# A change to a kernel

A Trainium2 kernel in Tile. Each change is traced through the code before it is run; then its result is given, and at the end why.

## The inputs

From the reference program:

~~~python
D_MODEL = 1024
BATCH = 1
SEQ = 256
DEPTH = 2
N_EVEN = (DEPTH + 1) // 2
N_ODD = DEPTH // 2
ALPHA = (2.0 * DEPTH) ** 0.25
BETA = (8.0 * DEPTH) ** -0.25
LN_EPS = 1e-5
POOL_WINDOWS = (2, 4, 8, 16)
POOL_GROUPS = len(POOL_WINDOWS)
POOL_CH = D_MODEL // 8
POOL_WIDTH = POOL_GROUPS * POOL_CH
HEAD_DIM = 64
N_Q_HEADS = D_MODEL // 128
N_KV_HEADS = 2
Q_GROUP = N_Q_HEADS // N_KV_HEADS
ATTN_WIDTH = N_Q_HEADS * HEAD_DIM
KV_WIDTH = N_KV_HEADS * HEAD_DIM
WINDOW = 128
BLOCK = 128
EVEN_IN = POOL_WIDTH + ATTN_WIDTH + 2 * KV_WIDTH
EVEN_MIX = POOL_WIDTH + ATTN_WIDTH
CHUNK = 128
SG_WIDTH = D_MODEL
SG_GROUPS = 8
SG_CH = SG_WIDTH // SG_GROUPS
D_FF = ((8 * D_MODEL // 3 + 127) // 128) * 128
N_EXPERTS = 8
TOP_K = 2
D_FF_EXPERT = 7 * D_MODEL // 2
kernel_name = "hybrid_pool_swa_gmlp_moe_deepnorm_adaln"
_first_inputs = setup_inputs
_narrow_inputs = setup_inputs
~~~

The reference program's inputs, by name, type and shape:

~~~text
x: float32 [1, 256, 1024]
c: float32 [1, 1024]
ada_w: float32 [2, 1024, 6144]
ada_b: float32 [2, 6144]
ln_g: float32 [2, 2, 1024]
ln_b: float32 [2, 2, 1024]
ev_w_in: float32 [1, 1024, 1280]
ev_pool_w: float32 [1, 4, 128, 128]
ev_pool_scale: float32 [1, 512]
ev_sink: float32 [1, 8]
ev_w_out: float32 [1, 1024, 1024]
od_w_in: float32 [1, 1024, 2048]
od_sg_ln_g: float32 [1, 1024]
od_sg_ln_b: float32 [1, 1024]
od_w_s: float32 [1, 8, 128, 128]
od_b_s: float32 [1, 8, 128]
od_w_out: float32 [1, 1024, 1024]
ffn_w_gate: float32 [1, 1024, 2816]
ffn_w_up: float32 [1, 1024, 2816]
ffn_w_down: float32 [1, 2816, 1024]
moe_w_router: float32 [1, 1024, 8]
moe_w_gate: float32 [1, 8, 1024, 3584]
moe_w_up: float32 [1, 8, 1024, 3584]
moe_w_down: float32 [1, 8, 3584, 1024]
~~~

## The kernel

This version passes the check below. Parts that the changes do not touch are left out, as marked.

~~~python
import math
import concourse.bass as bass
from concourse import masks, mybir
F32 = mybir.dt.float32
F32R = mybir.dt.float32r
I32 = mybir.dt.int32
AF = mybir.ActivationFunctionType
ALU = mybir.AluOpType
AX = mybir.AxisListType
P = 128
D = 1024
KD = D // P
S = 256
NT = S // P
ALPHA = (2.0 * 2) ** 0.25
EPS = 1e-5
DFF = 2816
NFB = DFF // P
FE = 3584
NFE = FE // 512
NE = 8
# ... lines 22 to 27 stand in the diff
RAW = "raw"
def trunk(*args, **kw):
    from contextlib import ExitStack
    with ExitStack() as es:
        trunk_(es, *args, **kw)
def trunk_(es, tc, stream, experts, blocks, x, xT, c, columns, ada_w, ln_g, ln_b, ev_w_in, pool_w, ev_sink, ev_w_out,
          od_w_in, od_sg_ln_g, od_sg_ln_b, w_sT, od_b_s, od_w_out, ffn_w_gate, ffn_w_up, ffn_w_down, out):
    nc = tc.nc
    V, A, G, T = nc.vector, nc.scalar, nc.gpsimd, nc.tensor
    QB = QW = nc.sync
    PSUM = bass.MemoryType.PSUM
    from contextlib import ExitStack
    ENG = mybir.EngineType
    es.enter_context(tc.manual_schedule(engines={ENG.SP}))
    in_order = es.enter_context(ExitStack())
# ... lines 43 to 49 stand in the diff
    last8 = pool("last8", 1)
    last4 = pool("last4", 1)
    sml = pool("sml", 2)
    w_in0 = ev_w_in[0]
    w_out0 = ev_w_out[0]
    expert_of = {0: 0}
    def cols(w, c0, n, k0=0, nk=KD):
        return w[k0 * P:(k0 + nk) * P, c0:c0 + n].reshape(nk, P, n).transpose(1, 0, 2)
    def rows(w, r0, nr=2):
        return w[r0:r0 + nr * P, :].reshape(nr, P, -1).transpose(1, 0, 2)
    def block(at, k):
        if isinstance(at, tuple):
# ... lines 62 to 66 left out
    def stack(ws):
        import numpy as np
        return np.stack(ws, 1)
    def wtile(dt, name):
        return wp.tile([P, 1024], dt, tag="w", name=name)
    class Stream:
# ... lines 73 to 93 left out
        def add(self, src, what=None, n=2):
            k = src.shape[1] // n
            self.units.append(range(len(self.halves), len(self.halves) + n))
            for i in range(n):
                self.put(src[:, i * k:(i + 1) * k], what)
        def put(self, src, what):
            self.halves.append(what)
            self.src.append((len(blocks), src.shape[1]))
            blocks.append(src)
        def add_expert(self, r, halves, what=None):
            self.units.append(range(len(self.halves), len(self.halves) + len(halves)))
            for i, k in halves:
                self.halves.append(what)
                self.src.append(((r, i), k))
        def load(self, place=None):
            src = block(*self.src[self.loaded])
            if place is None:
                place = wtile(F32, "raw")
                self.live += 1
            else:
                self.guests.add(self.loaded)
            raw = place.rearrange("p (k n) -> p k n", k=src.shape[1])
# ... lines 116 to 129 left out
        def step(self):
# ... lines 131 to 165 left out
        def soon(self, n, fn):
            self.todo.append((self.beats + n, fn))
# ... lines 168 to 173 left out
        def get(self):
            unit = self.units[self.gets]
            self.gets += 1
            self.flush(self.AGE)
            for i in unit:
                while i not in self.parts:
                    self.step()
                part = self.parts.pop(i)
                self.ready -= 1
                self.prefetch()
                if self.halves[i] == RAW:
                    for kk in range(part.shape[1]):
                        yield part[:, kk, :]
                    self.live -= i not in self.guests
                else:
                    hi, lo = part
                    for kk in range(hi.shape[1]):
                        yield hi[:, kk, :], lo[:, kk, :]
                    self.live -= 2
                if self.eager:
                    self.fill()
                self.beat()
    st = Stream()
# ... lines 197 to 199 left out
    def add_ada(l, part, kks):
        if (l, part) not in mod:
            mod[l, part] = cst.tile([P, KD], F32, name=f"mod{l}{part}")
        def work(kk, raw):
            i = l * 48 + part * 8 + kk
            V.tensor_tensor_reduce(raw[:, 0, :], raw[:, 0, :], cond, 1.0, adab[:, i:i + 1], ALU.mult, ALU.add,
                                   accum_out=mod[l, part][:, kk:kk + 1])
            if part in (2, 5) and kk % 4 == 3:
                st.late.append((st.gets, lambda: gate(kk // 4)))
        def gate(n):
            if n == 0:
                gates[l, part] = t4.tile([P, D], F32, tag="gt", name="gt")
            ps = psum_a[0]()
            for k in range(4):
                T.matmul(ps[:, k * P:(k + 1) * P], lhsT=mod[l, part][:, n * 4 + k:n * 4 + k + 1].to_broadcast([P, P]),
                         rhs=ident, start=True, stop=True)
            A.activation(gates[l, part][:, n * 512:(n + 1) * 512], ps, AF.Copy)
        for kk in kks:
# ... lines 218 to 222 left out
    for kk in range(KD):
        add_ada(0, 0, (kk,))
        add_ada(0, 1, (kk,))
        st.add(stack([w[kk] for w in w_qp]), RAW, 1)
        if kk % 4 == 0:
            st.add(cols(w_in0, 1024, 256, kk, 4), RAW, 1)
    n_in = len(st.halves)
    add_ada(0, 2, range(KD))
    for kk in range(KD):
        st.add(rows(w_out0, kk * P, 1), RAW, 1)
# ... lines 233 to 237 left out
    for g in range(NFB // 2 + 1):
        if g < NFB // 2:
            for i, w in enumerate((ffn_w_gate, ffn_w_up)):
                st.add(cols(w[0], g * 256, 256), None if g else RAW)
                for _ in range(ADA[g]):
                    add_ada(*rest.pop(0))
        if g:
            st.add(rows(ffn_w_down[0], g * 256 - 256))
    st.phase_end()
    for nh in range(2):
        for k0 in (0, 4):
            st.add(cols(od_w_in[0], D + nh * 512, 512, k0, 4), None if nh else RAW)
    for j in range(4):
        st.add(cols(od_w_in[0], j * 256, 256))
    for j in range(4):
        st.add(rows(od_w_out[0], j * 256))
        add_ada(*rest.pop(0))
    assert not rest
    st.phase_end()
# ... lines 257 to 269 stand in the diff
                st.add_expert(r, unit, RAW)
        else:
            unit = [half for k in ks for half in k]
# ... lines 273 to 279 stand in the diff
        if i > 0:
            expert_units(2, steps[i - 1])
    expert_units(2, steps[-1])
    st.phase_end()
    def mm3(ps, l, r, start, stop):
        T.matmul(ps, lhsT=l[0], rhs=r[0], start=start, stop=False)
        T.matmul(ps, lhsT=l[0], rhs=r[1], start=False, stop=False)
        T.matmul(ps, lhsT=l[1], rhs=r[0], start=False, stop=stop)
    oh0 = cst.tile([P, NT, P], F32, name="oh0")
    upto = oh0[:, 1, :]
    ident = cst.tile([P, P], F32, name="ident")
    masks.make_identity(nc, ident)
    ones = cst.tile([P, P], F32, name="ones")
    V.memset(ones, 1.0)
    mhalf = cst.tile([P, 1], F32, name="mhalf")
    V.memset(mhalf, -0.5)
    def bcast_row(row_ap, tag):
        bt = t4.tile([P, D], F32, tag=tag, name=tag, bufs=1)
        QB.dma_start(bt, row_ap.to_broadcast([P, D]))
        return bt
    psum_a = [None]
    def fold(ml, part, l, j, name):
        st.ensure(ada_end[ml, part + 1])
        sh, sc = mod[ml, part], mod[ml, part + 1]
        sa = cst.tile([P, KD], F32, name=name + "sa")
        sb = cst.tile([P, KD], F32, name=name + "sb")
        V.tensor_tensor(sa, lncol(0, l, j), sc, op=ALU.mult)
        V.tensor_tensor(sb, lncol(1, l, j), sc, op=ALU.mult)
        V.tensor_tensor(sb, sb, sh, op=ALU.add)
# ... lines 309 to 316 left out
    def rstd_of(mv):
        ve = sml.tile([P, 1], F32, tag="ve", name="ve")
        V.tensor_scalar(ve, mv[:, 1:2], EPS, None, op0=ALU.add)
        rs = sml.tile([P, 1], F32, tag="rs", name="rs")
        G.tensor_tensor(rs, ve, mhalf, op=ALU.pow)
        return mv[:, 0:1], rs
    def at_once(stages):
        for _ in stages:
            pass
    def affine_rows(l, j):
        return bcast_row(ln_g[l, j:j + 1, :], "lng"), bcast_row(ln_b[l, j:j + 1, :], "lnb")
    def next_x(z, rows):
        gr, br = rows
        for t in range(NT):
            xt[t] = t4.tile([P, D], F32, tag="x", name="x")
            V.tensor_tensor(xt[t], z[t], gr, op=ALU.mult)
            yield 3
            V.tensor_tensor(xt[t], xt[t], br, op=ALU.add)
            yield 3
    def select(pos, e, base, oh, small=False):
        for t in range(NT):
            dst, src = oh[:, t, :], slot
            if small:
                dst = dst.rearrange("p (b n) -> p b n", b=2)
                src = slot[:, 0:PLACES].unsqueeze(1).to_broadcast([P, 2, PLACES])
            V.tensor_scalar(dst, src, float(base), pos[:, t, e:e + 1], op0=ALU.add, op1=ALU.is_equal)
        return oh
    xt = [t4.tile([P, D], F32, tag="x", name=f"x{t}") for t in range(NT)]
    with ExitStack() as ph:
        ppool = lambda name, bufs, **kw: ph.enter_context(tc.tile_pool(name=name, bufs=bufs, **kw))
        t8 = ppool("t8", 1)
        slots = [(t8, "c"), (last8, "d"), (t8, "a"), (t8, "b")]
# ... lines 349 to 365 left out
        psy = ppool("psy", 4, space=PSUM)
        psa = ppool("psa", 4, space=PSUM)
# ... lines 368 to 373 left out
        attn = t4.tile([P, 4, S], F32, tag="gt", name="attn")
# ... lines 375 to 396 left out
        V.tensor_scalar(one_plus, one_plus, 1.0, None, op0=ALU.add)
# ... lines 398 to 411 left out
        st.AHEAD, st.AGE = 0, 99
# ... lines 413 to 417 left out
        held = last4.tile([P, 8, P], F32, tag="r", name="held")
# ... lines 419 to 427 left out
        def in_rows(kk):
            first, last = kk == 0, kk == KD - 1
# ... lines 430 to 452 left out
        for kk in range(KD):
# ... lines 454 to 458 left out
        st.ROOM = 12
# ... lines 460 to 520 left out
            o = hp.tile([P, 8, 64], F32, tag="hf", name="o")
# ... lines 522 to 529 left out
        def out_proj(src):
            y = [[psy.tile([P, 512], F32, tag="y", name="y") for _ in range(2)] for _ in range(NT)]
            yield y
            def add(ks, ts=range(NT)):
# ... lines 534 to 542 left out
            ws = list(zip(range(4, 8), list(st.get()) + list(st.get())))
# ... lines 544 to 567 left out
        ws = []
# ... lines 569 to 580 left out
        for kk in range(1, 4):
# ... lines 582 to 586 left out
        for kk in range(4, KD):
# ... lines 588 to 593 left out
        def norm_modulate(y, gt, mods, hf, use, split=True):
            z = [t4.tile([P, D], F32, tag="z", name="z", bufs=2) for _ in range(NT)]
            sa, sb = mods
            def stats(t):
                s6 = sml.tile([P, 2, 6], F32, tag="s6", name="s6")
                for h in range(2):
                    sl = slice(h * 512, h * 512 + 512)
# ... lines 601 to 622 left out
            for h in range(2):
                sl = slice(h * 512, h * 512 + 512)
# ... lines 625 to 630 left out
            for h in range(2):
                sl = slice(h * 512, h * 512 + 512)
# ... lines 633 to 639 left out
            hh, hl = (big([P, KD, S], F32R, name=n) for n in ("hh", "hl"))
# ... lines 641 to 646 left out
        hf = t8.tile([P, KD, S], F32, tag="a", name="hf")
        ws = [list(st.get()) for _ in range(2)]
        def gu_tile(t):
            ps = psa.tile([P, 2, S], F32, tag="a", name="psgu")
            for k in range(KD):
                for i in range(2):
                    T.matmul(ps[:, i, :], lhsT=hf[:, k, t * P:(t + 1) * P], rhs=ws[i][k], start=k == 0 and i == 0,
                             stop=k == KD - 1 and i == 1)
            gus.append(ps)
        def gu_act(t, ps):
            A.activation(gu0[:, t, :], ps[:, 0, :], AF.Silu)
            V.tensor_tensor(gu0[:, t, :], gu0[:, t, :], ps[:, 1, :], op=ALU.mult)
        gus = []
        z, h = norm_modulate(y, gates[0, 2], folded, hf, gu_tile)
# ... lines 661 to 664 left out
        y = [[psy.tile([P, 512], F32, tag="y", name="y") for _ in range(2)] for _ in range(NT)]
        acts = [big([P, 2, 2, S], F32R, name="acts") for _ in range(2)]
        NG = NFB // 2
        def ffn_gu(g):
            pss = [psa.tile([P, 2, S], F32, tag="a", name="psgu") for _ in range(2)]
            sg = hp.tile([P, 2, S], F32, tag="hf", name="sg")
            for i in range(2):
                for k, w in enumerate(st.get()):
# ... lines 673 to 678 left out
                if i == 0:
                    A.activation(sg, pss[0], AF.Silu)
            V.tensor_tensor(sg, sg, pss[1], op=ALU.mult)
            hi_lo(acts[g % 2][:, 0], acts[g % 2][:, 1], sg)
        def gu_turned():
            ps = psa.tile([P, 2, S], F32, tag="a", name="psT")
            for t in range(NT):
                for b in range(2):
                    T.transpose(ps[:, b, t * P:(t + 1) * P], gu0[:, t, b * P:(b + 1) * P], ident)
            hi_lo(acts[0][:, 0], acts[0][:, 1], ps)
        def ffn_down(g):
            act = [(acts[g % 2][:, 0, b, :], acts[g % 2][:, 1, b, :]) for b in range(2)]
            for b, w in enumerate(st.get()):
# ... lines 692 to 695 left out
        def ffn_down_last():
            units = [(acts[g % 2][:, :, b], w) for g in (NG - 2, NG - 1) for b, w in enumerate(list(st.get()))]
            for t in range(NT):
                for i, (act, w) in enumerate(units):
# ... lines 700 to 702 left out
        for g in range(1, NG):
            ffn_gu(g)
            if g == 1:
                at_once(next_x(z, affine_rows(0, 0)))
                earlier = cst.tile([P, NE, NE], F32, name="earlier")
                G.iota(earlier, pattern=[[1, NE], [-1, NE]], base=0, channel_multiplier=0, allow_small_or_imprecise_dtypes=True)
                G.tensor_scalar(earlier, earlier, 0.0, None, op0=ALU.is_gt)
                G.iota(upto, pattern=[[1, P]], base=0, channel_multiplier=-1, allow_small_or_imprecise_dtypes=True)
                G.tensor_scalar(upto, upto, 0.0, None, op0=ALU.is_ge)
                slot = cst.tile([P, P], F32, name="slot")
                G.iota(slot, pattern=[[1, P]], base=0, channel_multiplier=0, allow_small_or_imprecise_dtypes=True)
# ... lines 714 to 719 stand in the diff
            else:
                ffn_down(g - 1)
        ffn_down_last()
        st.AHEAD = 0
        sa, sb = fold(1, 0, 0, 1, "m1")
        ps2 = []
        hf = t8.tile([P, KD, S], F32, tag="b", name="hf")
        ws = list(st.get()) + list(st.get())
        def v_half(t):
            ps2.append(psa.tile([P, 512], F32, tag="a", name="psv"))
            for k, w in enumerate(ws):
                T.matmul(ps2[t], lhsT=hf[:, k, t * P:(t + 1) * P], rhs=w, start=k == 0, stop=k == KD - 1)
        z, h = norm_modulate(y, gates[0, 5], (sa, sb), hf, v_half)
        st.AHEAD = 8
        st.ROOM = 10
        st.prefetch()
        at_once(next_x(z, affine_rows(0, 1)))
        st.AGE = 99
        sg = big([P, 2, D], F32, name="sg")
        sgg, sgb = sg[:, 0, :], sg[:, 1, :]
        QB.dma_start(sgg, od_sg_ln_g[0:1, :].to_broadcast([P, D]))
        QB.dma_start(sgb, od_sg_ln_b[0:1, :].to_broadcast([P, D]))
        wsT = last4.tile([P, 8, P], F32, tag="r", name="wsT")
        QW.dma_start(wsT, w_sT)
        vn = [t4.tile([P, D], F32, tag="z", name="vn") for _ in range(NT)]
        s6s = [sml.tile([P, 2, 6], F32, tag="s6", name="s6") for _ in range(NT)]
        for n in range(2):
            if n:
                ps2 = [psa.tile([P, 512], F32, tag="a", name="psv") for _ in range(NT)]
                for u in range(2):
                    for k, w in enumerate(st.get()):
# ... lines 751 to 753 left out
            for t in range(NT):
                A.activation(vn[t][:, n * 512:(n + 1) * 512], ps2[t], AF.Gelu_apprx_tanh)
                V.bn_stats(s6s[t][:, n, :], vn[t][:, n * 512:(n + 1) * 512])
        for t in range(NT):
# ... lines 758 to 760 left out
            V.tensor_scalar(vn[t], vn[t], mu, rs, op0=ALU.subtract, op1=ALU.mult)
            V.tensor_tensor(vn[t], vn[t], sgg, op=ALU.mult)
            V.tensor_tensor(vn[t], vn[t], sgb, op=ALU.add)
        uT = big([P, KD, S], F32, name="uT")
        for u in range(4):
            if u == 3:
                st.AHEAD = 4
            ps = psa.tile([P, 2, S], F32, tag="a", name="psu")
            for k, w in enumerate(st.get()):
# ... lines 770 to 772 left out
            A.activation(uT[:, u * 2:u * 2 + 2, :], ps, AF.Gelu_apprx_tanh)
        ph_ = big([P, KD, S], F32R, name="ph_")
        pl_ = big([P, KD, S], F32R, name="pl_")
        for g in range(0, 8, 2):
            ps = psa.tile([P, 2, NT, P], F32, tag="a", name="pssv")
            for i in range(2):
                T.matmul(ps[:, i], lhsT=ident[0:8, g + i:g + i + 1].to_broadcast([8, P]),
                         rhs=bs.unsqueeze(1).to_broadcast([8, NT, P]), start=i == 0, stop=False)
# ... lines 781 to 784 left out
            pf = hp.tile([P, 2, S], F32, tag="hf", name="pf")
            V.tensor_tensor(pf, uT[:, g:g + 2, :], ps.rearrange("p g t n -> p g (t n)"), op=ALU.mult)
            hi_lo(ph_[:, g:g + 2, :], pl_[:, g:g + 2, :], pf)
        st.AHEAD = 8
        rows10 = affine_rows(1, 0)
        proj = out_proj((ph_, pl_))
        st.ROOM = 10
        y = next(proj)
        for _ in range(4):
            next(proj)
        st.ends.pop(0)
        st.AHEAD = 3
        at_once(proj)
        last = [None]
        def last8_half(n):
            if n == 0:
                last[0] = last8.tile([P, 2, D], F32, tag="d", name="guests")
            return last[0][:, n, :]
        st.extra = [lambda: last4.tile([P, D], F32, tag="r", name="guest"), lambda: last8_half(0), lambda: last8_half(1),
                    lambda: t4.tile([P, D], F32, tag="x", name="guest"), lambda: t4.tile([P, D], F32, tag="x", name="guest")]
        st.guest(2)
        st.ROOM = 4
# ... lines 807 to 810 left out
        st.AHEAD = 0
        ws = []
# ... lines 813 to 816 left out
        def dense(u, t):
            for kk in range(u * 4, u * 4 + 4):
                T.matmul(pg0[t], lhsT=hT[:, kk, t * P:(t + 1) * P], rhs=ws[kk], start=kk == 0, stop=kk == KD - 1)
        def tile_there(t):
            if t == 0:
                ws.extend(st.get())
# ... lines 823 to 827 left out
        z, _ = norm_modulate(y, gates[1, 2], (sa, sb), hT, tile_there, split=False)
        st.guest(2)
        lg = cst.tile([P, NT, NE], F32, name="lg")
        V.tensor_copy(lg, pslg[:, 0:NT * NE].rearrange("p (t e) -> p t e", t=NT))
        mask = cst.tile([P, NT, NE], F32, name="mask")
        table = cst.tile([P, 6, NE], F32, name="table")
        posm, gate, counts = table[:, 0:2, :], table[:, 2:4, :], table[:, 4, :]
        V.tensor_copy(table[:, 5, :], slot[:, 0:NE])
        rank = cst.tile([P, NT, NE], F32, name="rank")
        for t in range(NT):
            oth = lg[:, t:t + 1, :].to_broadcast([P, NE, NE])
            own = lg[:, t, :].unsqueeze(2).to_broadcast([P, NE, NE])
            gtr = sml.tile([P, NE, NE], F32, tag="gtr", name="gtr", bufs=1)
            eq = sml.tile([P, NE, NE], F32, tag="eq", name="eq", bufs=1)
            V.tensor_tensor(gtr, oth, own, op=ALU.is_gt)
            V.tensor_tensor(eq, oth, own, op=ALU.is_equal)
            V.tensor_tensor(eq, eq, earlier, op=ALU.mult)
            V.tensor_tensor(gtr, gtr, eq, op=ALU.add)
            V.tensor_reduce(rank[:, t, :], gtr, op=ALU.add, axis=AX.X)
        V.tensor_scalar(mask, rank, 2.0, None, op0=ALU.is_lt)
        mx = sml.tile([P, NT], F32, tag="mx", name="mx")
        V.tensor_reduce(mx, lg, op=ALU.max, axis=AX.X)
        V.tensor_tensor(gate, lg, mx.unsqueeze(2).to_broadcast([P, NT, NE]), op=ALU.subtract)
        st.AHEAD = 4
        st.prefetch()
        A.activation(gate, gate, AF.Exp)
        ps = psa.tile([P, 512], F32, tag="a", name="pspos")
# ... lines 855 to 859 left out
        V.tensor_tensor(posm, mask, ps[:, 0:NT * NE].rearrange("p (t e) -> p t e", t=NT), op=ALU.mult)
        V.tensor_scalar(posm, posm, -1.0, None, op0=ALU.add)
        V.tensor_copy(counts, ps[:, 2 * NE:3 * NE])
        V.tensor_tensor(gate, gate, mask, op=ALU.mult)
        sm = sml.tile([P, NT], F32, tag="sme", name="sme")
        V.tensor_reduce(sm, gate, op=ALU.add, axis=AX.X)
        V.reciprocal(sm, sm)
        V.tensor_tensor(gate, gate, sm.unsqueeze(2).to_broadcast([P, NT, NE]), op=ALU.mult)
        select(posm, 0, 0, oh0)
        ws.extend(st.get())
# ... lines 870 to 872 left out
        g0 = t4.tile([P, NT, 512], F32, tag="gt", name="g0")
        for t in range(NT):
            A.activation(g0[:, t, :], pg0[t], AF.Copy)
    with ExitStack() as ph:
        ppool = lambda name, bufs, **kw: ph.enter_context(tc.tile_pool(name=name, bufs=bufs, **kw))
        mA = ppool("mA", 1)
        mB = ppool("mB", 1)
        ma = ppool("ma", 2)
        m2 = ppool("m2", 2)
        m1 = ppool("m1", 1)
        psa = ppool("psa2", 2, space=PSUM)
        psy = ppool("psy2", 2, space=PSUM)
        pst = ppool("pst2", 2, space=PSUM)
        yacc = xt
        def gather(oh, q, n=P):
            ps = pst.tile([P, 4, P], F32, tag="t", name="psg")
            for k in range(4):
                kk = q * 4 + k
                for t in range(NT):
                    T.matmul(ps[:, k, 0:n], lhsT=z[t][:, kk * P:(kk + 1) * P], rhs=oh[:, t, 0:n],
                             start=t == 0, stop=t == NT - 1)
            return ps[:, :, 0:n]
        def affine(dst, ps, q):
            for k in range(4):
                kk = q * 4 + k
                A.activation(dst[:, k, :], ps[:, k, :], AF.Identity, scale=sa[:, kk:kk + 1], bias=sb[:, kk:kk + 1])
        def expert_in(s, res):
            r = RANKS[s]
# ... lines 901 to 918 stand in the diff
                hf = m2.tile([P, 4, P], F32, tag="hf", name="hf")
                affine(hf, ps, q)
                yield 1
                A.activation(hh[:, sl, :], hf, AF.Copy)
                yield 1
                V.tensor_tensor(hl[:, sl, :], hf, hh[:, sl, :], op=ALU.subtract)
                yield 10
            if s == NE - 1:
                ungated, oh = oh, m1.tile([P, NT, P], F32, tag="oh", name="og", bufs=2)
# ... lines 928 to 938 stand in the diff
                st.soon(n, lambda: by_halves(stages))
        halves_of = [slice(b * PLACES, (b + 1) * PLACES) for b in range(2)]
        def up_gate(step, h, ps):
            s, fs = step
            if RANKS[s] not in SMALL:
                for u in range(2):
                    for k, w in enumerate(st.get()):
                        kk = u * 4 + k
                        mm3(ps, sl2(h, lambda a: a[:, kk, :]), w, kk == 0, kk == KD - 1)
                return
            ws = st.get()
            for kk in range(0, KD, 2):
                if len(fs) == 2:
                    w = [next(ws) for _ in range(4)]
                    pairs = [(w[k], w[2 + k]) for k in range(2)]
                else:
                    w = [next(ws) for _ in range(2)]
                    pairs = [(w[k][:, 0:S], w[k][:, S:2 * S]) for k in range(2)]
                for k, pair in enumerate(pairs):
                    for rows_, w in zip(halves_of, pair):
# ... lines 959 to 964 stand in the diff
            small = RANKS[s] in SMALL
            n = 2 if small and len(fs) == 1 else 4
            for k in range(n):
                T.transpose(ps[:, k, :], act[:, k * P:(k + 1) * P], ident)
            ah = ma.tile([P, 4, P], F32 if small else F32R, tag="ah", name="ah")
            al = None if small else ma.tile([P, 4, P], F32R, tag="al", name="al")
            res[:] = ah, al
            yield 1
            A.activation(ah[:, 0:n, :], ps[:, 0:n, :], AF.Copy)
            if not small:
# ... lines 975 to 981 stand in the diff
            elif small:
                ws = st.get()
                for kk in range(4):
                    pair = [next(ws) for _ in range(2)]
                    for n in range(2):
# ... lines 987 to 992 stand in the diff
                for u in range(2):
                    for k, w in enumerate(st.get()):
                        kk = u * 2 + k
                        for n in range(2):
                            mm3(y[n], sl2(aT, lambda a: a[:, kk, :]), sl2(w, lambda a: a[:, n * 512:(n + 1) * 512]),
# ... lines 998 to 1007 stand in the diff
        def expert_out(y, res):
# ... lines 1009 to 1014 stand in the diff
                V.tensor_tensor(yf[:, sl], y[n], gt[:, sl], op=ALU.mult)
                yield 1
# ... lines 1017 to 1033 stand in the diff
                    yield 1
        def load_raw(r, i, k):
            raw_units[0] += 1
            if raw_units[0] % 2:
                w2 = last8.tile([P, 2, D], F32, name="w2", tag="d")
                ws = [w2[:, i, :] for i in range(2)]
            else:
                ws = [mp.tile([P, D], F32, name="w2", tag="hl") for mp in (mA, mB)]
            raw = []
            for half, w in enumerate(ws):
                src = block((r, i + half), k)
                w = w.rearrange("p (k n) -> p k n", k=k)
                nc.sync.dma_start(w, src)
                raw += [w[:, j, :] for j in range(k)]
            return raw
        raw_units = [0]
        def overflow(r, base):
            oh = select(pos_by, r, base, m1.tile([P, NT, P], F32, tag="oh", name="oh", bufs=2))
# ... lines 1052 to 1058 stand in the diff
                    ps = psa.tile([P, 512], F32, tag="a", name="ps2")
                    for k0 in (0, 4):
                        r_ = load_raw(r, f * 12 + w * 4 + k0 // 2, 2)
# ... lines 1062 to 1068 stand in the diff
                for k in range(4):
                    T.transpose(ps[:, k, :], act[:, k * P:(k + 1) * P], ident)
                aT = m2.tile([P, 4, P], F32, tag="hf", name="aT2")
                A.copy(aT, ps)
                if f == NFE - 1:
                    for n in range(2):
                        r_ = load_raw(r, f * 12 + 8 + n * 2, 2)
                        for kk in range(4):
                            T.matmul(y[n], lhsT=aT[:, kk, :], rhs=r_[kk], start=False, stop=kk == 3)
                    continue
                for u in range(2):
                    r_ = load_raw(r, f * 12 + 8 + u * 2, 1)
                    for k in range(2):
                        kk = u * 2 + k
                        for n in range(2):
                            T.matmul(y[n], lhsT=aT[:, kk, :], rhs=r_[k][:, n * 512:(n + 1) * 512],
                                     start=f == 0 and kk == 0, stop=False)
            yf = mB.tile([P, D], F32, tag="hh", name="yf2")
            for n in range(2):
                sl = slice(n * 512, n * 512 + 512)
                V.tensor_tensor(yf[:, sl], y[n], gt[:, sl], op=ALU.mult)
            ps = pst.tile([P, 512], F32, tag="t", name="pso2")
            for t in range(NT):
                T.transpose(ps[:, t * P:(t + 1) * P], oh[:, t, :], ident)
            ohT = m1.tile([P, S], F32, tag="oh", name="ohT2", bufs=2)
            A.copy(ohT, ps[:, 0:S])
            at_once(scatter(r, ohT, (yf,)))
# ... lines 1096 to 1101 stand in the diff
        def sort():
            key = sml.tile([P, NE], F32, tag="key", name="key", bufs=1)
            V.tensor_copy(key, counts)
            V.memset(key[:, 0:1], -1.0)
            oth, own = key.unsqueeze(1).to_broadcast([P, NE, NE]), key.unsqueeze(2).to_broadcast([P, NE, NE])
            less = sml.tile([P, NE, NE], F32, tag="gtr", name="less", bufs=1)
            eq = sml.tile([P, NE, NE], F32, tag="eq", name="eq", bufs=1)
            V.tensor_tensor(less, oth, own, op=ALU.is_lt)
            V.tensor_tensor(eq, oth, own, op=ALU.is_equal)
            yield 1
            V.tensor_tensor(eq, eq, earlier, op=ALU.mult)
            V.tensor_tensor(less, less, eq, op=ALU.add)
            order = sml.tile([P, NE], F32, tag="order", name="order", bufs=1)
            V.tensor_reduce(order, less, op=ALU.add, axis=AX.X)
            yield 1
            V.tensor_tensor(eq, order.unsqueeze(1).to_broadcast([P, NE, NE]), slot[:, 0:NE].unsqueeze(2).to_broadcast([P, NE, NE]),
                            op=ALU.is_equal)
            for i in range(6):
                V.tensor_tensor(less, eq, table[:, i, :].unsqueeze(1).to_broadcast([P, NE, NE]), op=ALU.mult)
                V.tensor_reduce(by_rank[:, i, :], less, op=ALU.add, axis=AX.X)
                if i % 2:
                    yield 1
            over = sml.tile([1, NE + 1], F32, tag="over", name="over", bufs=1)
            V.tensor_tensor(over[:, 0:NE], by_rank[0:1, 4, :], places[0:1, :], op=ALU.subtract)
# ... lines 1126 to 1129 left out
        by_halves(sort())
        prev = None
        for i, step in enumerate(steps):
            s, fs = step
            final = i == len(steps) - 1
            if fs[0] == 0 and s > 0:
                cur = nxt
            if step == (0, (2,)):
                for r in range(1, NE):
                    expert_of[r] = nc.values_load(found[:, r:r + 1], engines=[ENG.SP], min_val=0, max_val=NE - 1)
            if (3 in fs) and s + 1 < NE:
                nxt = [None, None]
                by_halves(expert_in(s + 1, nxt))
# ... lines 1143 to 1148 stand in the diff
            if (s, fs[0]) == (3, 0):
# ... lines 1150 to 1172 stand in the diff
                    by_halves(expert_out(y, ys))
                    st.soon(10, lambda a=(RANKS[pstep[0]], pohT, ys): by_halves(scatter(*a)))
            prev = (step, aT, ohT)
        while st.todo:
            st.beat()
# ... lines 1178 to 1189 stand in the diff
            down_half(step, aT, y, n)
            V.tensor_tensor(yf[n], y[n], gt[:, halves[n]], op=ALU.mult)
        mus = [None] * NT
        def summed_up(t, n):
            ps = total[n][t]
            T.matmul(ps, lhsT=ohT[:, t * P:(t + 1) * P], rhs=yf[n], start=False, stop=True)
            V.bn_stats(s6[t][:, n, :], ps)
            if n == 1:
# ... lines 1198 to 1200 left out
                if t == 0:
                    G.tensor_scalar(nb, mu, -1.0, rs, op0=ALU.mult, op1=ALU.mult)
        nb = sml.tile([P, 1], F32, tag="nb", name="nb")
        for n in range(2):
            for t in range(NT):
                T.matmul(total[n][t], lhsT=ident, rhs=yacc[t][:, halves[n]], start=True, stop=False)
# ... lines 1207 to 1211 left out
        for t, (mu, rs) in enumerate(mus):
            for n in (1, 0):
                o = ma.tile([P, 512], F32, tag=("ah", "al")[n], name="o")
                src, dst = total[n][t], out[0, t * P:(t + 1) * P, halves[n]]
                if t == 0 and n == 1:
                    A.activation(o, src, AF.Identity, scale=rs, bias=nb)
                    G.tensor_tensor(o, o, lng[:, halves[n]], op=ALU.mult)
                    G.tensor_tensor(o, o, lnb[:, halves[n]], op=ALU.add)
                    A.dma_start(dst, o)
                else:
                    V.scalar_tensor_tensor(src, src, mu, lng[:, halves[n]], op0=ALU.subtract, op1=ALU.mult)
                    V.scalar_tensor_tensor(o, src, rs, lnb[:, halves[n]], op0=ALU.mult, op1=ALU.add)
# ... lines 1224 to 1227 left out
def kernel(**inputs):
# ... lines 1229 to 1234 left out
    for name in _SMALL:
        a = np.ascontiguousarray(inputs[name])
        arrays[f"in_{name}"] = a
        args[name] = nc.dram_tensor(f"in_{name}", a.shape, mybir.dt.from_np(a.dtype), kind="ExternalInput").ap()
    def laid_out(name, a):
        arrays[f"in_{name}"] = np.ascontiguousarray(a)
        args[name] = nc.dram_tensor(f"in_{name}", a.shape, F32, kind="ExternalInput").ap()
# ... lines 1242 to 1271 left out
~~~

## The check

Each version is built for the chip and then run in the instruction-level simulator with its race detector on. The run must end, and the outputs must be finite and agree with the reference within bounds. A version can fail by a data race, a semaphore race, a deadlock, NaN or inf, wrong values, a read of memory that it has not written, or a refusal by the build. The simulator fills memory that was never written with NaN and refuses most reads of bytes that still belong to an earlier tile. Tile gives a tile its slot at its first write; tiles of one tag take their slots in the order in which the code first writes them, while other ready work may be reordered; a deadlock over slots is found when the kernel is built.

## Change 1, to the kernel above

~~~diff
--- before.py
+++ after.py
@@ -22,6 +22,8 @@
 RANKS = (0, 1, 7, 6, 2, 5, 4, 3)
 SMALL = (1, 2, 3)
 PLACES = 64
+MIDDLE = (4, 5, 6, 7)
+MORE = 32
 EXPERT = 12 * NFE
 WINDOWS = (2, 4, 8, 16)
 BIG = 1e33
@@ -43,7 +45,7 @@
     engines = {ENG.DVE, ENG.PE, ENG.Activation, ENG.Pool}
     in_order.enter_context(tc.manual_schedule(engines=engines))
     pool = lambda name, bufs, **kw: es.enter_context(tc.tile_pool(name=name, bufs=bufs, **kw))
-    NW = 34
+    NW = 30
     wp = pool("wp", NW)
     cst = pool("cst", 1)
     t4 = pool("t4", 2)
@@ -257,13 +259,17 @@
     def expert_units(stage, step):
         s, fs = step
         r = RANKS[s]
+        if r in MIDDLE and stage < 2:
+            if stage == 0:
+                st.add_expert(r, [(f * 12 + w * 4 + u, 2) for u in range(4) for w in range(2) for f in fs], RAW)
+            return
         if stage < 2:
             ks, what = [[(f * 12 + stage * 4 + u, 2) for u in range(4)] for f in fs], None
         elif fs[-1] == NFE - 1:
             ks, what = [[(fs[0] * 12 + 8 + n * 2 + u, 2) for u in range(2)] for n in range(2)], None
         else:
             ks, what = [[(f * 12 + 8 + u, 1) for u in range(4)] for f in fs], None
-        if r in SMALL:
+        if r in SMALL or r in MIDDLE:
             if len(fs) == 2:
                 ks = [[half for pair in zip(*ks) for half in pair]]
             for unit in ks:
@@ -273,7 +279,7 @@
             for u in range(2):
                 st.add_expert(r, unit[u * 2:u * 2 + 2], RAW if (s, fs[0], stage) == (0, 0, 0) else what)
     steps = [(s, fs) for s in range(NE) for fs in
-             (((0, 1), (2, 3), (4, 5), (6,)) if RANKS[s] in SMALL else [(f,) for f in range(NFE)])]
+             (((0, 1), (2, 3), (4, 5), (6,)) if RANKS[s] in SMALL + MIDDLE else [(f,) for f in range(NFE)])]
     for i, step in enumerate(steps):
         for stage in range(2):
             expert_units(stage, step)
@@ -714,6 +720,7 @@
                 places = cst.tile([P, NE], F32, name="places")
                 G.memset(places, float(P))
                 G.memset(places[:, SMALL[0]:SMALL[-1] + 1], float(PLACES))
+                G.memset(places[:, MIDDLE[0]:MIDDLE[-1] + 1], float(PLACES + MORE))
             if g == NG - 1:
                 st.ends.pop(0)
                 st.AHEAD, st.ROOM = 2, 9
@@ -901,18 +908,22 @@
             small = r in SMALL
             oh = select(pos_by, r, 0, m1.tile([P, NT, P], F32, tag="oh", name="oh", bufs=2), small) if s else oh0
             here = (mA, mB)[s % 2]
-            if small:
-                h = here.tile([P, KD, PLACES], F32, tag="hh", name="hs")
+            middle = r in MIDDLE
+            n = PLACES if small else PLACES + MORE if middle else P
+            if small or middle:
+                h = here.tile([P, KD, n], F32, tag="hh", name="hs")
             else:
                 h = hh, hl = tuple(here.tile([P, KD, P], F32R, tag=n, name=n) for n in ("hh", "hl"))
             ohT = m1.tile([P, S], F32 if s == NE - 1 else F32R, tag="ohT", name="ohT", bufs=2)
-            res[:] = h, ohT
+            if middle:
+                ohM = m1.tile([P, 2, S], F32R, tag="ohM", name="ohM", bufs=2)
+            res[:] = h, (ohT, ohM) if middle else ohT
             yield 10
             for q in range(2):
                 sl = slice(q * 4, q * 4 + 4)
-                ps = gather(oh, q, PLACES if small else P)
+                ps = gather(oh, q, n)
                 yield 1
-                if small:
+                if small or middle:
                     affine(h[:, sl, :], ps, q)
                     yield 10
                     continue
@@ -928,11 +939,25 @@
                 for t in range(NT):
                     V.tensor_scalar(oh[:, t, :], ungated[:, t, :], gate_by[:, t, r:r + 1], None, op0=ALU.mult)
                 yield 2
+            if middle:
+                oh = select(pos_by, r, 0, m1.tile([P, NT, P], F32, tag="oh", name="oh", bufs=2), True)
+                more = m1.tile([P, NT, P], F32, tag="oh", name="more", bufs=2)
+                for t in range(NT):
+                    V.tensor_scalar(more[:, t, :].rearrange("p (b n) -> p b n", b=4),
+                                    slot[:, PLACES:PLACES + MORE].unsqueeze(1).to_broadcast([P, 4, MORE]), 0.0,
+                                    pos_by[:, t, r:r + 1], op0=ALU.add, op1=ALU.is_equal)
+                yield 2
             ps = pst.tile([P, 512], F32, tag="t", name="pso")
             for t in range(NT):
                 T.transpose(ps[:, t * P:(t + 1) * P], oh[:, t, :], ident)
+            if middle:
+                for t in range(NT):
+                    T.transpose(ps[:, S + t * P:S + (t + 1) * P], more[:, t, :], ident)
             yield 1
             A.activation(ohT, ps[:, 0:S], AF.Copy)
+            if middle:
+                for n in range(2):
+                    A.activation(ohM[:, n, :], ps[:, S:2 * S], AF.Copy, scale=quarters[:, n:n + 1])
         def by_halves(stages):
             n = next(stages, None)
             if n:
@@ -959,6 +984,44 @@
                         T.matmul(ps[rows_, 0:w.shape[-1]], lhsT=h[:, kk + k, :], rhs=w, start=kk + k == 0, stop=kk + k == KD - 1)
             for _ in ws:
                 pass
+        def both(step, h, pg, pu, pm):
+            s, fs = step
+            ws = st.get()
+            for kk in range(0, KD, 2):
+                w = [next(ws) for _ in range(4 * len(fs))]
+                for k in range(2):
+                    if len(fs) == 2:
+                        g, u = (w[k], w[2 + k]), (w[4 + k], w[6 + k])
+                    else:
+                        g, u = ((a[:, 0:S], a[:, S:2 * S]) for a in (w[k], w[2 + k]))
+                    n = g[0].shape[-1]
+                    flags = dict(start=kk + k == 0, stop=kk + k == KD - 1)
+                    for ps, pair in ((pg, g), (pu, u)):
+                        for rows_, a in zip(halves_of, pair):
+                            T.matmul(ps[rows_, 0:n], lhsT=h[:, kk + k, 0:PLACES], rhs=a, **flags)
+                    for b, a in enumerate(u + g):
+                        T.matmul(pm[b * MORE:(b + 1) * MORE, 0:n], lhsT=h[:, kk + k, PLACES:], rhs=a, **flags)
+            for _ in ws:
+                pass
+        def act_T_both(step, act, actm, res):
+            n = 2 if len(step[1]) == 1 else 4
+            ah = ma.tile([P, 4, P], F32, tag="ah", name="ah")
+            am = ma.tile([P, 4, 2 * MORE], F32, tag="al", name="am")
+            res[:] = ah, am
+            ps = pst.tile([P, 4, P], F32, tag="t", name="psT")
+            for k in range(n):
+                T.transpose(ps[:, k, :], act[:, k * P:(k + 1) * P], ident)
+            yield 1
+            A.activation(ah[:, 0:n, :], ps[:, 0:n, :], AF.Copy)
+            ps = pst.tile([P, 4, 2 * MORE], F32, tag="t", name="psTm")
+            for k in range(n):
+                T.transpose(ps[:, k, :], actm[0:2 * MORE, k * P:(k + 1) * P], ident[0:2 * MORE, 0:2 * MORE])
+            yield 1
+            V.tensor_copy(am[:, 0:n, :], ps[:, 0:n, :])
+        def down_more(am, k, b, w, y, first, last):
+            for n, a in w:
+                q = b * 2 + n
+                T.matmul(y[q * MORE:(q + 1) * MORE, :], lhsT=am[:, k, b * MORE:(b + 1) * MORE], rhs=a, start=first, stop=last)
         def act_T(step, act, res):
             s, fs = step
             ps = pst.tile([P, 4, P], F32, tag="t", name="psT")
@@ -975,7 +1038,7 @@
                 V.tensor_tensor(al, ps, ah, op=ALU.subtract)
         def down(step, aT, y):
             s, fs = step
-            small = RANKS[s] in SMALL
+            small = RANKS[s] in SMALL + MIDDLE
             if fs[-1] == NFE - 1:
                 for n in range(2):
                     down_half(step, aT, y, n)
@@ -987,6 +1050,10 @@
                         for rows_, w in zip(halves_of, pair):
                             T.matmul(y[n][rows_, :], lhsT=aT[0][:, kk, rows_], rhs=w[:, n * 512:(n + 1) * 512],
                                      start=fs[0] == 0 and kk == 0, stop=False)
+                    if RANKS[s] in MIDDLE:
+                        for b, w in enumerate(pair):
+                            down_more(aT[1], kk, b, [(n, w[:, n * 512:(n + 1) * 512]) for n in range(2)], y[2],
+                                      fs[0] == 0 and kk == 0, False)
                 for _ in ws:
                     pass
             else:
@@ -998,10 +1065,13 @@
                                 fs[0] == 0 and kk == 0, False)
         def down_half(step, aT, y, n):
             ws = list(st.get())
-            if RANKS[step[0]] in SMALL:
+            if RANKS[step[0]] in SMALL + MIDDLE:
                 for k in range(2):
                     for b, rows_ in enumerate(halves_of):
                         T.matmul(y[n][rows_, :], lhsT=aT[0][:, k, rows_], rhs=ws[b * 2 + k], start=False, stop=k == 1)
+                    if RANKS[step[0]] in MIDDLE:
+                        for b in range(2):
+                            down_more(aT[1], k, b, [(n, ws[b * 2 + k])], y[2], False, k == 1)
             else:
                 for k, w in enumerate(ws):
                     mm3(y[n], sl2(aT, lambda a: a[:, k, :]), w, False, k == 3)
@@ -1009,6 +1079,9 @@
             yhl = last8.tile([P, 2, D], F32R, tag="d", name="yhl")
             yh, yl = yhl[:, 0, :], yhl[:, 1, :]
             res[:] = yh, yl
+            if len(y) == 3:
+                yq = m1.tile([P, 2, 512], F32R, tag="yq", name="yq")
+                res.append(yq)
             sls = [slice(n * 512, n * 512 + 512) for n in range(2)]
             yf = last4.tile([P, D], F32, tag="r", name="yf")
             for n, sl in enumerate(sls):
@@ -1017,17 +1090,27 @@
             for sl in sls:
                 A.activation(yh[:, sl], yf[:, sl], AF.Copy)
                 yield 1
+            if len(y) == 3:
+                ym = m2.tile([P, 512], F32, tag="hf", name="ym")
+                V.tensor_tensor(ym, y[2], gtm, op=ALU.mult)
+                yield 1
+                A.activation(yq[:, 0, :], ym, AF.Copy)
             for sl in sls:
                 V.tensor_tensor(yl[:, sl], yf[:, sl], yh[:, sl], op=ALU.subtract)
                 yield 1
+            if len(y) == 3:
+                V.tensor_tensor(yq[:, 1, :], ym, yq[:, 0, :], op=ALU.subtract)
         def scatter(r, ohT, ys):
             for t in range(NT):
                 for n in range(2):
                     sl = slice(n * 512, n * 512 + 512)
                     ps = pst.tile([P, 512], F32, tag="t", name="pssc")
-                    for i, yy in enumerate(ys):
-                        T.matmul(ps, lhsT=ohT[:, t * P:(t + 1) * P], rhs=yy[:, sl], start=i == 0,
-                                 stop=i == len(ys) - 1)
+                    oT, oM = ohT if isinstance(ohT, tuple) else (ohT, None)
+                    ops = [(oT, yy[:, sl]) for yy in ys[:2]]
+                    if oM is not None:
+                        ops += [(oM[:, n, :], ys[2][:, i, :]) for i in range(2)]
+                    for i, (l, yy) in enumerate(ops):
+                        T.matmul(ps, lhsT=l[:, t * P:(t + 1) * P], rhs=yy, start=i == 0, stop=i == len(ops) - 1)
                     yield 1
                     V.scalar_tensor_tensor(yacc[t][:, sl], ps, gate_by[:, t, r:r + 1], yacc[t][:, sl],
                                            op0=ALU.mult, op1=ALU.add)
@@ -1052,7 +1135,7 @@
             h2 = mA.tile([P, KD, P], F32, tag="hh", name="h2")
             for q in range(2):
                 affine(h2[:, q * 4:q * 4 + 4, :], gather(oh, q), q)
-            y = [psa.tile([P, 512], F32, tag="b", name="y2") for _ in range(2)]
+            y = [psa.tile([P, 512], F32, tag="b", name="y2", bufs=1), psy.tile([P, 512], F32, tag="m", name="y2", bufs=1)]
             for f in range(NFE):
                 gu = []
                 for w in range(2):
@@ -1062,7 +1145,7 @@
                         for k in range(4):
                             T.matmul(ps, lhsT=h2[:, k0 + k, :], rhs=r_[k], start=k0 + k == 0, stop=k0 + k == KD - 1)
                     gu.append(ps)
-                act = m2.tile([P, 512], F32, tag="act", name="act2")
+                act = m2.tile([P, 512], F32, tag="act", name="act2", bufs=3)
                 A.activation(act, gu[0], AF.Silu)
                 V.tensor_tensor(act, act, gu[1], op=ALU.mult)
                 ps = pst.tile([P, 4, P], F32, tag="t", name="psT2")
@@ -1096,6 +1179,11 @@
         gt = gates[1, 5]
         cur = [None, None]
         at_once(expert_in(0, cur))
+        quarters = cst.tile([P, 2], F32, name="quarters")
+        for q in range(4):
+            for n in range(2):
+                G.memset(quarters[q * MORE:(q + 1) * MORE, n:n + 1], float(q % 2 == n))
+        gtm = cst.tile([P, 512], F32, name="gtm")
         by_rank = cst.tile([P, 6, NE], F32, name="by_rank")
         pos_by, gate_by = by_rank[:, 0:2, :], by_rank[:, 2:4, :]
         found = cst.tile([1, NE + 1], I32, name="found")
@@ -1143,6 +1231,10 @@
             if step == (0, (5,)):
                 cnt = nc.values_load(found[:, NE:NE + 1], min_val=0, max_val=S)
                 by_halves(next_x(z, rows10))
+            if step == (0, (4,)):
+                for q in range(4):
+                    A.activation(gtm[q * MORE:(q + 1) * MORE, :], gt[q * MORE:(q + 1) * MORE, q % 2 * 512:q % 2 * 512 + 512],
+                                 AF.Copy)
             if (s, fs[0]) == (1, 2):
                 for t in range(NT):
                     A.activation(xt[t], xt[t], AF.Copy, scale=ALPHA)
@@ -1150,23 +1242,36 @@
                 lng, lnb = affine_rows(1, 1)
             h, ohT = cur
             aT = [None, None]
-            n = 256 if RANKS[s] in SMALL and len(fs) == 1 else 512
+            n = 256 if RANKS[s] in SMALL + MIDDLE and len(fs) == 1 else 512
             pg = psa.tile([P, 512], F32, tag="a", name="pg")
-            pu = psa.tile([P, 512], F32, tag="b", name="pu")
+            pu = psa.tile([P, 512], F32, tag="b", name="pu", bufs=1)
             if i == 0:
                 for t in range(NT):
                     T.matmul(pg, lhsT=oh0[:, t, :], rhs=g0[:, t, :], start=t == 0, stop=t == NT - 1)
+            elif RANKS[s] in MIDDLE:
+                pm = psa.tile([P, 512], F32, tag="a", name="pm")
+                both(step, h, pg, pu, pm)
             else:
                 up_gate(step, h, pg)
-            act = m2.tile([P, 512], F32, tag="act", name="act")
+            act = m2.tile([P, 512], F32, tag="act", name="act", bufs=3)
             A.activation(act[:, 0:n], pg[:, 0:n], AF.Silu)
-            up_gate(step, h, pu)
-            V.tensor_tensor(act[:, 0:n], act[:, 0:n], pu[:, 0:n], op=ALU.mult)
-            st.soon(1 if final else 2 if n == 256 else 6, lambda step=step, act=act, aT=aT: by_halves(act_T(step, act, aT)))
+            if RANKS[s] in MIDDLE:
+                actm = m2.tile([P, 512], F32, tag="act", name="actm", bufs=3)
+                half = slice(0, 2 * MORE)
+                A.activation(actm[half, 0:n], pm[2 * MORE:, 0:n], AF.Silu)
+                V.tensor_tensor(act[:, 0:n], act[:, 0:n], pu[:, 0:n], op=ALU.mult)
+                V.tensor_tensor(actm[half, 0:n], actm[half, 0:n], pm[half, 0:n], op=ALU.mult)
+                st.soon(2 if n == 256 else 4, lambda step=step, act=act, actm=actm, aT=aT: by_halves(act_T_both(step, act, actm, aT)))
+            else:
+                up_gate(step, h, pu)
+                V.tensor_tensor(act[:, 0:n], act[:, 0:n], pu[:, 0:n], op=ALU.mult)
+                st.soon(1 if final else 2 if n == 256 else 6, lambda step=step, act=act, aT=aT: by_halves(act_T(step, act, aT)))
             if prev is not None:
                 pstep, paT, pohT = prev
                 if pstep[1][0] == 0:
                     y = [psy.tile([P, 512], F32, tag="y", name="y") for _ in range(2)]
+                    if RANKS[pstep[0]] in MIDDLE:
+                        y.append(psy.tile([P, 512], F32, tag="m", name="ym", bufs=1))
                 down(pstep, paT, y)
                 if pstep[1][-1] == NFE - 1:
                     ys = [None, None]
@@ -1178,12 +1283,12 @@
         in_order.close()
         with tc.If(cnt > 0):
             for r in range(NE):
-                for base in (PLACES, PLACES + P) if r in SMALL else (P,):
+                for base in (PLACES, PLACES + P) if r in SMALL else (PLACES + MORE, PLACES + MORE + P) if r in MIDDLE else (P,):
                     overflow(r, base)
         es.enter_context(tc.manual_schedule(engines=engines))
         step, aT, ohT = prev
         halves = [slice(n * 512, n * 512 + 512) for n in range(2)]
-        yf = [m2.tile([P, 512], F32, tag="act", name="yf") for _ in range(2)]
+        yf = [m2.tile([P, 512], F32, tag="act", name="yf", bufs=3) for _ in range(2)]
         s6 = [sml.tile([P, 2, 6], F32, tag="s6", name="s6") for _ in range(NT)]
         total = [[pool_.tile([P, 512], F32, tag=tag, name="total") for _ in range(NT)] for pool_, tag in ((pst, "t"), (psa, "a"))]
         def last_half(n):
~~~

### Trace

1. Hunks in order.
 - Constants: `MIDDLE = (4, 5, 6, 7)`, `MORE = 32`; `NW` 34 to 30.
 - `expert_units`: middle ranks get one gate+up unit, RAW; down units laid out like SMALL. `steps` pairs their blocks.
 - `places[:, 4:8]` = 96.
 - `expert_in`: `h` [P,8,96] F32; new `ohM` [P,2,S] (m1, 2 slots); second `select`, `more` (tag `oh`); extra transposes.
 - New `both`, `act_T_both`, `down_more`; `down`/`down_half` also fill `y[2]`.
 - `expert_out`: `yq` (m1), `ym` (m2 `hf`); `scatter` adds two products.
 - `overflow`: `y2` on tags `b` and `m`; `act` gets 3 slots.
 - `quarters`, `gtm` in cst; loop creates `pm` (tag `a`), `actm` (tag `act`), `y[2]` (tag `m`). Overflow bases 96 and 224.

2. PSUM total. `psa2`: `a` 2, `b` 1; `psy2`: `y` 2, `m` 1; `pst2`: `t` 2. That is 8 banks, exactly the eight per partition. `psTm` is [P,4,64] F32, 1 KiB, inside one bank.

3. SBUF. Growth: `ohM` 2x2 KiB, `yq` 4 KiB, one more `act` slot 2 KiB, `gtm` 2 KiB, `quarters` a few bytes: about 12 KiB. Four fewer `w` tiles give back 4 x 4 KiB = 16 KiB. In the first phase only the 2 KiB of `gtm` and `quarters` grow. Space closes.

4. Weight order. For `fs=(0,1)` the unit is, per u: (w0,f0), (w0,f1), (w1,f0), (w1,f1), two chunks each: 16 halves. `both` takes `4 * len(fs)` = 8 chunks per two kk: `w[k], w[2+k]` are gate f0,f1 and `w[4+k], w[6+k]` are up. First trip kk=0 is u=0, middle kk=4 is u=2, last kk=6 is u=3. For `fs=(6,)` four chunks come, w[k] gate and w[2+k] up, split at 256. The single get matches `return` with nothing added in stage 1. All halves are RAW, so `next` gives plain slices.

5. Does `next(ws)` lower `live` before the four held halves have been read? Yes, but the slot itself is not freed until the last matmul of its tile. A DMA for tile j waits on a tile about 30 earlier, whose matmuls need at most a few following tiles. No cycle arises. The lines of `fill` and `prefetch` that use `NW` and `ROOM` are left out; the held group here is only four tiles.

6. Banks in `both`. `pg[rows_]` and `pu[rows_]` use partitions 0:64 and 64:128. `pm[b*MORE:(b+1)*MORE]` uses starts 0, 32, 64, 96 with M=32 and K=128. Four accumulation groups share one bank with `start` each. The Trainium skill's PSUM page says that `first_mm` clears bits for the bank times the quadrants written, and groups in different quadrants are independent. Each group owns one quadrant, so no group is cleared. The TensorE page gives output starts 0/32/64/96 as legal.

7. `enumerate(u + g)`: up in quadrants 0,1; gate in 2,3. `A.activation(actm[half, 0:n], pm[2 * MORE:, 0:n], AF.Silu)` puts silu(gate) on rows 0:64; the multiply uses `pm[half]`, up. It depends on the Silu through `actm`, so ScalarE and VectorE do not read the `pm` bank together. b=0 on rows 0:32, b=1 on 32:64.

8. Slots of `a` and `b`. First writes in `both`: pg, pu, pm. Step i's pg, pm fill both `a` slots; step i+1's pg waits on the Silu of step i, already issued. `pu` with one slot waits on the previous multiply, also issued earlier. No reader stands behind its successor's writer.

9. `act_T_both`. `act` transposes give `ah`; `actm[0:64, ...]` with a 64x64 identity gives [128,64], matching `ps[:, k, :]`. For n=256 only k=0,1 are written and `down_half` reads k in range(2). `am` shares tag `al` at smaller size. Timing for the paired blocks: delay 4 before an 8-beat `down`, or before a 4-beat final `down`; stages at 4, 5, 6. The next use of `aT` follows a further gate/up pass of at least 8 beats. `act` lives end before the next step's first write, so three slots suffice.

10. Down. In `down`, kk=0..3, pair (f0,f1): quadrant q=b*2+n gets `start` only at fs[0]==0, kk==0, once for each of four q. In the last block `ws[b*2+k]` has 512 columns of half n; act columns 0:256 were cut at b*256, chunk b*2+k. `y[2]` quadrant q then holds half n = q%2, block b. `gtm` copies `gt` columns `q % 2 * 512` on the same partitions: matching. It is written at step (0,(4,)), before the first middle expert at s=2.

11. `expert_in` for middle. First `select` is 128 wide, gather takes 96. Tag `oh`, two slots: first `oh`, second `oh`, then `more` reuses the first, whose last gather is already issued. `more` compares with slots 64..95 repeated four times; transposed, row b*32+j marks the token of slot 64+j. `quarters[:, n]` keeps quadrants with q%2==n. `quarters` is set after `expert_in(0)`, which is rank 0 and does not read it. Its writes have 32-partition starts on GpSimd in SBUF. `scale=quarters[:, n:n + 1]` is a [P,1] scale, a form the ScalarE page allows.

12. Tuple `ohT`: s=7 is rank 3, SMALL, so the final `ohT[:, t*P...]` stays a tile. `overflow` passes a tile and `(yf,)`; `ys[:2]` works.

13. Is `yq` written before `scatter` reads it? `expert_out` yields: 2 for the products, 2 for `yh`, 1 after `ym`, 2 for `yl`; `yq[:, 1]` comes at beat 7. `scatter` starts at 10. `res.append(yq)` keeps the same list object that the lambda holds. All operands of the scatters that follow `expert_out` are F32R, as yh/yl are. The sum over 128 partitions of `ohM[:, n]` and `yq` adds b=0 and b=1 of half n: correct.

14. `ohM`/`ohT` slots: s+2's first write comes about 35 beats after step (2,3) of s+1 starts; scatter of s starts 10 beats after roughly the same point and has four psum tiles. It ends before. `y[2]` with one slot is read by `ym` at beat 4 of `expert_out`, early in the gate/up pass that comes before the next expert's first `down`.

15. Capacity: 96 slots, overflow bases 96 and 224 cover up to 256. `places` agrees, so `cnt` triggers properly. In `overflow`, `y2` takes `b` and `m`, both released by then, while the last expert's `y` keeps tag `y`. mB `hl` is now first used in `load_raw`, which writes before it reads.

16. Weighing: no fault follows from the printed lines. The riskiest access is the four-group `pm`/`y[2]` bank, closed by `pm[b * MORE:(b + 1) * MORE, 0:n]` owning one quadrant per group. The remaining doubt is the unprinted loader with 30 tiles and builder acceptance of the [P,1] scale with Copy. The forecast is a pass.

Verdict before the run: it passes the check (chance of passing: 83 in 100).

### Result

The version passed the check. It also gave the right result on a Trainium2 chip.

## Why change 1 passed

A near version deadlocked:

~~~text
DeadlockException: Deadlock detected!
Tile y2_9102 (needed by I-9071, BassTileConditionalBlock from kernel.py::1282) is waiting for a slot of tag 'y' of pool 'psy2' (bufs=3); only 2 of that tag's slots are held (by y_8874, y_8875), but this control-flow block can't start until as many are free as its body uses.
If the tiles on a line above must be live at the same time, raise bufs= for their tag or give some of them another tag.
  line 1357, in kernel: with tile.TileContext(nc) as tc:
~~~

From that version to this one:

~~~diff
--- before.py
+++ after.py
@@ -889,5 +889,5 @@
         m1 = ppool("m1", 1)
         psa = ppool("psa2", 2, space=PSUM)
-        psy = ppool("psy2", 3, space=PSUM)
+        psy = ppool("psy2", 2, space=PSUM)
         pst = ppool("pst2", 2, space=PSUM)
         yacc = xt
@@ -1136,5 +1136,5 @@
             for q in range(2):
                 affine(h2[:, q * 4:q * 4 + 4, :], gather(oh, q), q)
-            y = [psy.tile([P, 512], F32, tag="y", name="y2") for _ in range(2)]
+            y = [psa.tile([P, 512], F32, tag="b", name="y2", bufs=1), psy.tile([P, 512], F32, tag="m", name="y2", bufs=1)]
             for f in range(NFE):
                 gu = []
@@ -1270,5 +1270,7 @@
                 pstep, paT, pohT = prev
                 if pstep[1][0] == 0:
-                    y = [psy.tile([P, 512], F32, tag="y", name="y") for _ in range(3 if RANKS[pstep[0]] in MIDDLE else 2)]
+                    y = [psy.tile([P, 512], F32, tag="y", name="y") for _ in range(2)]
+                    if RANKS[pstep[0]] in MIDDLE:
+                        y.append(psy.tile([P, 512], F32, tag="m", name="ym", bufs=1))
                 down(pstep, paT, y)
                 if pstep[1][-1] == NFE - 1:
~~~

The tightest place is the `tc.If(cnt > 0)` block. Across it the last expert's two `y` tiles stay live: earlier `down` calls wrote them, and `down_half(step, aT, y, n)` finishes them after the block. They hold both slots of tag `y`.

The rule comes from the message: the block "can't start until as many are free as its body uses". In the near version `psy2` had three `y` slots and `overflow` took two more `y` tiles for `y2`. `y_8874` and `y_8875` held two and one was free, fewer than the body uses. Their release lies after the block, so the wait had no end.

This version keeps the budget of eight banks (`a` 2, `b` 1, `y` 2, `m` 1, `t` 2) but takes `y2` from `tag="b"` and `tag="m"`. The last `pu` is read by the `act` multiply before the block. The last `ym` belongs to s=6 (rank 4) and is read in that expert's `expert_out`; s=7 is rank 3, in `SMALL`, and takes no `m` tile. Both slots are therefore free at the block, and `y` is not asked for there. The kernel before the change was protected alike: its `y2` tiles used two slots of tag `b`.

The trace in hindsight. The forecast was right. Step 15 decides it: `y2` takes `b` and `m`, "both released by then, while the last expert's `y` keeps tag `y`". It asserts the releases without deriving them, and step 16 ranks the `pm` bank as the riskiest access instead of this block.

Step 5 leaves one count open: it answers yes to lowering `live` "before the four held halves have been read". Eight `next` calls end three halves; the fourth lowers `live` only on the following `next`. Step 5 also rests on left-out lines of the loader.

The result settles the open doubts on 30 `w` tiles and on the [P,1] scale with `AF.Copy`, for this build and this chip run.

To carry over. When PSUM slots are regrouped around a Tile `tc.If` block, count per tag the tiles its body uses over the whole block, and where they are as many as that tag's `bufs` or more, check that no other tile of that tag is live across the block.
